# A change to a kernel

A Trainium2 kernel in raw Bass. Each change is traced through the code before it is run; then its result is given, and at the end why.

## The inputs

From the reference program:

~~~python
D_MODEL = 1024
BATCH = 1
SEQ = 1024
DEPTH = 1
ATTN_HEADS = 8
KV_HEADS = 2
Q_PER_KV = ATTN_HEADS // KV_HEADS
HEAD_DIM = 64
D_ATTN = ATTN_HEADS * HEAD_DIM
D_KV = KV_HEADS * HEAD_DIM
WINDOW = 128
BLOCK = 128
NUM_BUCKETS = 32
MAX_DISTANCE = 128
D_SSM = 512
SSM_GROUP = 16
N_SSM_GROUPS = D_SSM // SSM_GROUP
SSM_STATE = 64
N_DIRS = 2
N_BRANCHES = 2
EPS = 1e-6
NEG_INF = -1e30
D_IN = D_ATTN + 2 * D_KV + D_ATTN + 2 * D_SSM + N_BRANCHES * D_MODEL
SPLITS = (D_ATTN,
          D_ATTN + D_KV,
          D_ATTN + 2 * D_KV,
          2 * D_ATTN + 2 * D_KV,
          2 * D_ATTN + 2 * D_KV + D_SSM,
          2 * D_ATTN + 2 * D_KV + 2 * D_SSM)
GRID_W = 64
CTX_LEN = 256
D_RWKV = 512
D_CONV = 512
RWKV_HEAD = 64
RWKV_HEADS = D_RWKV // RWKV_HEAD
CONV_WIDTH = 3
LORA_W = 64
LORA_A = 64
LORA_G = 128
N_EXPERTS = 16
EC_CAPACITY = 2
D_EXPERT = 1024
NORM_EPS = 1e-6
GN_EPS = 64e-5
RWKV_COLS = 3 * D_RWKV + LORA_W + LORA_A + LORA_G
CONV_COLS = 3 * D_CONV
def setup_inputs(seed=0):
    out = dict(first_inputs(seed))
    for name, value in second_inputs(seed + 1).items():
        if name != "x":
            out[name + "_2"] = value
    return out
def setup_inputs(seed=0):
    import zlib
    import numpy as np
    out = dict(_drawn_inputs(seed))
    spreads = {}
    factors = {'norm_gain': 8.0,
     'b_gate': 8.0,
     'attn_sink': 8.0,
     'rel_bias_table': 2.845,
     'ssm_a_re': 64.0,
     'ssm_a_im': 40.56,
     'ssm_log_dt': 40.432,
     'ssm_b_re': 54.728,
     'ssm_b_im': 53.576,
     'ssm_c_re': 53.4,
     'ssm_c_im': 53.264,
     'b_glu': 8.0,
     'ctx_2': 16.882,
     'c_ctx_2': 23.427,
     'norm1_g_2': 5.202,
     'norm2_g_2': 35.408,
     'w_lora_up_2': 64.0,
     'a0_2': 2.703,
     'k_k_2': 43.808,
     'k_a_2': 4.899,
     'gn_g_2': 180.909,
     'gn_b_2': 200.0,
     'final_g_2': 7.427,
     'w0_2': 3.311}
    for name, (base, spread) in spreads.items():
        noise = np.random.default_rng([zlib.crc32(name.encode()), seed]).standard_normal(out[name].shape)
        drawn = base * np.exp(spread * noise) if base else spread * noise
        out[name] = __import__('jax').numpy.asarray(drawn.astype(out[name].dtype))
    for name, factor in factors.items():
        out[name] = (out[name] * factor).astype(out[name].dtype)
    return out
~~~

## The kernel

This version passes the check below. Parts that the changes do not touch are left out, as marked.

~~~python
import concourse.bass as bass
from concourse import mybir
from concourse.alu_op_type import AluOpType as ALU
from contextlib import ExitStack
from itertools import product
f32 = mybir.dt.float32
u32 = mybir.dt.uint32
f32r = mybir.dt.float32r
ACT = mybir.ActivationFunctionType
AX = mybir.AxisListType
ds = bass.ds
P = 128
S = 1024
D = 1024
# ... lines 15 to 17 left out
HD, PAIRS = 64, 4
NEG = -1e30
PJ_FREE, PJ_Q, PJ_K, PJ_V, PJ_ZA, PJ_ZS, PJ_N = 2, 2, 6, 7, 8, 12, 16
GC, GN, ST = 16, 32, 64
# ... lines 22 to 25 left out
GP = PG // 2
# ... lines 27 to 46 left out
class Phase:
# ... lines 48 to 58 left out
    def ps(self, name, shape):
        return self.ctx.enter_context(self.nc.psum_tensor(f"{self.name}_{name}", shape, f32))
# ... lines 61 to 63 left out
def load_constants(nc, name, loads):
    with Phase(nc, name) as ph:
        loaded = ph.sem("loaded")
        with nc.Block() as block:
            @block.sync
            def _(sp):
                for dst, src in loads:
                    sp.dma_start(dst, src).then_inc(loaded, 16)
                sp.wait_ge(loaded, 16 * len(loads))
def split_weights(nc, pool, me, passed, raw, hi, lo, done):
    me.step(nc.gpsimd.tensor_copy(hi, raw))
    hold(pool, passed)
    nc.gpsimd.tensor_tensor(lo, raw, hi.bitcast(f32), ALU.subtract).then_inc(done, 1)
# ... lines 77 to 82 left out
def project_main(nc, T, I, parts, pj, rot, kept):
# ... lines 84 to 87 left out
    with Phase(nc, "pr") as ph:
# ... lines 89 to 122 left out
        with nc.Block() as block:
            @block.sync
            def _(sp):
                def load(n):
                    if n:
                        sp.wait_ge(q["w_split"], n)
                    sp.dma_start(w[:], I["w_main"][n]).then_inc(q["w_loaded"], 16)
# ... lines 130 to 135 left out
            def _(pool):
                for n in range(BLOCKS):
                    pool.wait_ge(q["w_loaded"], 16 * n + 16)
# ... lines 139 to 144 left out
            def _(pe):
                def turned(a, r):
                    pe.wait_ge(q["bv_ready"], 2 * a + r + 1)
                    pe.wait_ge(q["v_ready"], 2 * a + r)
                    for d in range(DG):
                        last = nc.tensor.transpose(pv[:, d // 4, (d % 4) * P:(d % 4 + 1) * P], bv[:, r, d].rearrange("p t c -> p (t c)"), T.ident[:])
                    last.then_inc(q["v_turned"], 1)
                def taps(a):
                    pe.wait_ge(q["ca_ready"], a + 1)
                    pe.wait_ge(q["kern_ready"], 2 * a)
                    def tap(d, gp, e, r, where, ks, stop):
                        half, dg = slice(e * ST, (e + 1) * ST), d * GP + gp
# ... lines 157 to 182 left out
            def _(act):
                def evacuate(n):
                    act.wait_ge(summed[0], n + 1)
                    vacant(act, n)
                    nc.scalar.activation(pj[:, PJ_FREE + n, halves[0]], acc[:, 2 * (n % 2), :], ACT.Copy).then_inc(evacuated[0], 1)
                def stage(a, r):
                    act.wait_ge(q["v_turned"], 2 * a + r + 1)
                    if a:
                        act.wait_ge(q["v_stored"], 16 * 2 * a)
                    nc.scalar.activation(vst[:, r].rearrange("p (b x) -> p b x", b=2), pv[:], ACT.Copy).then_inc(q["v_ready"], 1)
                    act.wait_ge(q["v_ready"], 2 * a + r + 1)
# ... lines 194 to 222 left out
            def _(dve):
# ... lines 224 to 234 left out
                def evacuate():
# ... lines 236 to 238 left out
                    V.tensor_copy(pj[:, PJ_FREE + n, halves[1]], acc[:, 2 * (n % 2) + 1, :]).then_inc(evacuated[1], 1)
# ... lines 240 to 287 left out
                tb = pj[:, 0:2, :].rearrange("p r (k q c) -> p (r k) q c", k=2, c=GC)
# ... lines 289 to 298 left out
                def inputs(a):
# ... lines 300 to 302 left out
                    for r in range(2):
                        if a:
                            dve.wait_ge(q["v_turned"], 2 * a - 1 + r)
# ... lines 306 to 344 left out
                row, col = rot.row, rot.col
                one = [s(10).unsqueeze(2), s(9).unsqueeze(2)]
                unit(one, 1)
                for n in range(3):
                    src = one if n == 0 else [row[:, r, :, n:n + 1] for r in range(2)]
                    cmul([row[:, r, :, n + 1:n + 2] for r in range(2)], 1, src, src)
                for r in range(2):
                    me.mark(V.tensor_copy(row[:, r, :, 1:2], row[:, r, :, 3:4]))
                    me.mark(V.memset(row[:, r, :, 0:1], 1.0 - r))
                    me.mark(V.memset(col[:, r, :, 0:1], 1.0 - r))
                me.wait()
                powers(row, ROW_I)
                unit([row[:, r] for r in range(2)], ROW_I)
                evacuate()
                eighth = [row[:, r, :, 8:9] for r in range(2)]
# ... lines 360 to 363 left out
                while blocks:
                    evacuate()
def attention(nc, T, I, pj, hT, uc, trow_dram, sinks):
    W, KEYS, ITS = I["onehot"].shape[1], 3 * P, 2 * NB
    fill = {0: (2, 0), 1: (2, 1), 2: (3, 0), 3: (3, 1), 5: (4, 0), 6: (4, 1), 7: (5, 0), 8: (5, 1), 10: (6, 0), 11: (6, 1), 12: (7, 0), 13: (7, 1)}
    with Phase(nc, "attn") as ph:
        w = ph.sb("w", [P, KD, 512])
        bias = ph.sb("bias", [P, 8, KEYS])
        oh = ph.sb("oh", [32, W])
        tb = ph.sb("tb", [32, 8])
        mk = ph.sb("mk", [8, W])
        row = ph.sb("row", [8, W])
        vrow = ph.sb("vrow", [P, NB, P])
        sc = ph.sb("sc", [P, 4, 4 * KEYS])
# ... lines 378 to 395 stand in the diff
            @block.sync
            def _(sp):
                sp.dma_start(oh[:], I["onehot"]).then_inc(q["loaded"], 16)
                sp.dma_start(tb[:], I["rel_table"]).then_inc(q["loaded"], 16)
                sp.dma_start(mk[:], I["maskrow"].to_broadcast([8, W])).then_inc(q["loaded"], 16)
                sp.dma_start(w[:], I["w_u"]).then_inc(q["w_loaded"], 16)
                sp.wait_ge(q["masked"], 2)
                sp.dma_start(trow_dram, row[:]).then_inc(q["row_stored"], 16)
                sp.wait_ge(q["row_stored"], 16)
                sp.dma_start(bias[:], bass.AP(trow_dram.tensor, W - (4 * P - 1), [[1, P], [W, 8], [1, KEYS]])).then_inc(q["b_loaded"], 16)
                sp.wait_ge(q["b_loaded"], 16)
# ... lines 407 to 413 stand in the diff
                        nc.gpsimd.tensor_scalar(p[:, h], p[:, h], rec[:, it % 4, h:h + 1], None, ALU.mult).then_inc(q["probs"], 1)
            @block.scalar
            def _(act):
                def u_out(t):
# ... lines 418 to 424 stand in the diff
                    nc.scalar.activation(pT[:, it % 2, 0:nb, :], pP[:, 0:nb, :], ACT.Copy).then_inc(q["evacuated"], 1)
                nc.scalar.activation(pj[:, PJ_K, :], pj[:, PJ_K, :], ACT.Copy, scale=HD ** -0.5).then_inc(q["k_ready"], 1)
                act.wait_ge(q["v_turned"], 1)
                nc.scalar.activation(vrow[:].rearrange("p (b n) c -> p b (n c)", b=2), pP[:, 0:2, :], ACT.Copy).then_inc(q["v_ready"], 1)
                for b in range(8):
                    nc.scalar.activation(pj[:, PJ_ZA + b, :], pj[:, PJ_ZA + b, :], ACT.Silu).then_inc(q["silu_done"], 1)
                    if b in (3, 7):
                        u_out(b // 4)
                for it in range(ITS + 3):
# ... lines 434 to 440 stand in the diff
                            nc.scalar.activation(p[:, h], p[:, h], ACT.Exp, bias=nm[:, it % 4, h:h + 1], accum_out=sm[:, it % 4, h:h + 1]).then_inc(q["expd"], 1)
                        nc.scalar.activation(es[:, it % 4], es[:, it % 4], ACT.Exp).then_inc(q["sink_exp"], 1)
                    if it in fill and fill[it][1]:
                        u_out(fill[it][0])
            @block.tensor
            def _(pe):
                def inputs(t, ks):
                    for k in ks:
                        if k == 0 and t:
                            pe.wait_ge(q["u_ready"], t)
                        last = nc.tensor.matmul(pU[:], tokens[:, k, t, :], w[:, k, :], start=(k == 0), stop=(k == KD - 1))
# ... lines 452 to 472 stand in the diff
                        pe.wait_ge(q["evacuated"], it)
                    else:
                        pe.wait_ge(q["v_ready"], 1)
                    for j in range(nb):
                        for h in range(4):
# ... lines 478 to 494 stand in the diff
                last.then_inc(q["v_turned"], 1)
                pe.wait_ge(q["w_loaded"], 16)
                inputs(0, range(KD))
                inputs(1, range(KD))
                for it in range(ITS + 3):
                    if it < ITS:
                        scores(it)
                    if it in fill:
                        t, part = fill[it]
                        inputs(t, range(4 * part, 4 * part + 4))
                    if it >= 3:
                        values(it - 3)
                    if 2 <= it < ITS + 2:
                        turn(it - 2)
            @block.vector
            def _(dve):
# ... lines 511 to 525 stand in the diff
                    me.mark(V.tensor_tensor(es[:, s], snk, mx[:, s], ALU.subtract))
                    me.step(V.tensor_scalar(nm[:, s], mx[:, s], -1.0, None, ALU.mult))
                    dve.sem_inc(q["shifted"], 1)
                def invert(it):
                    s = it % 4
                    dve.wait_ge(q["expd"], 4 * it + 4)
                    dve.wait_ge(q["sink_exp"], it + 1)
# ... lines 533 to 548 stand in the diff
                        shift(it)
                    if 1 <= it < ITS + 1:
                        invert(it - 1)
                    if it >= 3:
                        gate(it - 3)
def s5(nc, T, uc, I, yT, pj, rot, kept, branch):
    DG = 2 * GP
    W = 2 * DG * NCH
    with Phase(nc, "s5") as ph:
        v = ph.sb("v", [P, 2, DG, P])
        ca = ph.sb("ca", [P, 2, DG, CT + 1, GC])
        wi = ph.sb("wi", [P, PG, CT, GC])
        um = ph.sb("um", [P, 2, PG, P])
        turn = ph.sb("turn", [P, 2, 2, DG, NCH])
        part = ph.sb("part", [P, DG, NCH])
# ... lines 564 to 566 left out
        ma, mb, ws = (pj[:, 2 * i:2 * i + 2, :].rearrange("p r (d n) -> p r d n", n=NCH) for i in range(3))
        pZ = ph.ps("pZ", [P, 4, 512])
        pB = ph.ps("pB", [P, 2, 512])
        pU = ph.ps("pU", [P, 512])
        pF = ph.ps("pF", [P, 512])
        out = pj[:, 6, :].rearrange("p (s n) -> p s n", s=2)
        wb = pj[:, 7, :].rearrange("p (s k n) -> p s k n", s=2, k=4)
        b_loaded = [ph.sem(f"b_loaded{s}") for s in range(2)]
        stored = [ph.sem(f"stored{s}") for s in range(2)]
        names = ("b_summed", "b_ready", "v_loaded", "c_loaded", "u_turned", "u_ready", "zs", "z_used", "x_ready", "y_done", "gelu_done", "y_back", "y_turned", "own", "pown",
                 "zero", "table", "table_used", "decays", "scanned")
        q = {n: ph.sem(n) for n in names}
        sides = (slice(0, GP), slice(GP, DG))
        def rotations(eng, me, a):
            dg = [slice(a * DG + i * GP, a * DG + (i + 1) * GP) for i in range(2)]
# ... lines 582 to 591 left out
        with nc.Block() as block:
            @block.sync
            def _(sp):
# ... lines 595 to 604 left out
                def weights(b):
                    if b >= 2:
                        sp.wait_ge(q["b_summed"], 2 * b - 2)
                    sp.dma_start(wb[:, b % 2], I["w_merge"][b, :, 2 * KD:2 * KD + 4]).then_inc(b_loaded[b % 2], 16)
# ... lines 609 to 646 left out
            def _(act):
# ... lines 648 to 652 left out
                def branches(*units):
                    for u in units:
                        act.wait_ge(q["b_summed"], u + 1)
# ... lines 656 to 693 left out
            def _(pe):
                def branches(*units):
                    for u in units:
                        b, h = u // 2, u % 2
                        if h == 0:
                            pe.wait_ge(b_loaded[b % 2], 16 * (b // 2) + 16)
# ... lines 700 to 703 left out
                        last.then_inc(q["b_summed"], 1)
# ... lines 705 to 723 left out
                def outputs(a):
# ... lines 725 to 728 left out
                    for gp in range(GP):
# ... lines 730 to 732 left out
                        for r in range(2):
                            for d in range(2):
                                for e in range(2):
                                    half, dg = slice(e * ST, (e + 1) * ST), d * GP + gp
# ... lines 737 to 767 left out
            def _(dve):
# ... lines 769 to 772 left out
                flat = lambda m: m.rearrange("p d n -> p (d n)")
# ... lines 774 to 802 left out
def glu(nc, wglu, bglu, yT, pj):
    with Phase(nc, "glu") as ph:
# ... lines 805 to 807 left out
        w_loaded, summed, sig, gated, done = (ph.sem(n) for n in ("w_loaded", "summed", "sig", "gated", "done"))
        todo = [(e, h) for e in range(4) for h in range(2)]
        with nc.Block() as block:
            @block.sync
            def _(sp):
                sp.dma_start(w[:], wglu).then_inc(w_loaded, 16)
            @block.tensor
            def _(pe):
                pe.wait_ge(w_loaded, 16)
# ... lines 817 to 824 left out
            def _(act):
                for n, (e, h) in enumerate(todo):
                    act.wait_ge(summed, n + 1)
                    if n >= 2:
                        act.wait_ge(gated, n - 1)
                    nc.scalar.activation(sg[:, n % 2, :], acc[:, n % 2, :], ACT.Sigmoid, bias=bglu[:, e:e + 1]).then_inc(sig, 1)
            @block.vector
            def _(dve):
                for n, (e, h) in enumerate(todo):
# ... lines 834 to 838 left out
                    nc.vector.tensor_tensor(z, sg[:, n % 2, :], z, ALU.mult).then_inc(gated, 1)
def merge(nc, w_dram, bg, hT, pj, merged, branch):
    with Phase(nc, "merge") as ph:
# ... lines 842 to 849 left out
        w_loaded = [ph.sem(f"w_loaded{s}") for s in range(2)]
        w_used, w_split, split_own, b_loaded, b_used, h_hi, h_lo = (
            ph.sem(n) for n in ("w_used", "w_split", "split_own", "b_loaded", "b_used", "h_hi", "h_lo"))
        a_loaded = ph.sem("a_loaded")
        summed, sig, weighed, done, passed = (ph.sem(n) for n in ("summed", "sig", "weighed", "done", "passed"))
        with nc.Block() as block:
            @block.sync
            def _(sp):
                for b in range(KD):
                    sp.dma_start(merged[:, b, :], branch[b]).then_inc(a_loaded, 16)
                with sp.Fori(0, KD) as b:
                    for s in range(2):
                        sp.wait_ge(w_split, 2 * b + s + 1)
                        sp.dma_start(w[:, s], w_dram[ds(b, 1), :, s * KD:(s + 1) * KD].rearrange("o p k f -> (o p) k f")).then_inc(w_loaded[s], 16)
                    sp.wait_ge(b_used, b + 1)
                    sp.dma_start(wb[:], w_dram[ds(b, 1), :, 2 * KD + 4:3 * KD].rearrange("o p k f -> (o p) k f")).then_inc(b_loaded, 16)
            @block.gpsimd
            def _(pool):
                with pool.Fori(0, KD) as b:
                    for s in range(2):
                        me = Own(pool, split_own, 2 * b + s, 1)
                        pool.wait_ge(w_loaded[s], 16 * b + 16)
# ... lines 872 to 875 left out
            def _(pe):
# ... lines 877 to 880 left out
                with pe.Fori(0, KD) as b:
# ... lines 882 to 890 left out
                    pe.wait_ge(b_loaded, 16 * b + 16)
# ... lines 892 to 899 left out
            def _(act):
                for k in range(KD):
                    nc.scalar.activation(hh[:, k, :], hT[:, k, :], ACT.Copy).then_inc(h_hi, 1)
                with act.Fori(0, KD) as b:
                    for h in range(2):
                        act.wait_ge(summed, 2 * b + h + 1)
                        hold(act, passed)
                        for r in range(2):
                            nc.scalar.activation(sg[:, h, r, :], acc[:, 4 * h + r, :], ACT.Sigmoid,
                                                 bias=bg[:, ds(b + KD * r, 1)]).then_inc(sig, 1)
# ... lines 910 to 924 left out
def out_norm(nc, name, parts, late, w_dram, split, x_dram, gate, gain, y_dram):
    wh, wl = split
    with Phase(nc, name) as ph:
        w = ph.sb("w", [P, 4, D])
        row = ph.sb("row", [P, D])
# ... lines 930 to 939 left out
        w_loaded = [ph.sem(f"w_loaded{s}") for s in range(4)]
# ... lines 941 to 943 left out
        with nc.Block() as block:
            @block.sync
            def _(sp):
# ... lines 947 to 950 left out
                for k in range(KD):
# ... lines 952 to 958 left out
                    sp.dma_start(w[:, k % 4, :], w_dram[:, k, :]).then_inc(w_loaded[k % 4], 16)
                    if k < 2:
                        sp.dma_start(xt[:, k, :], x_dram[k * P:(k + 1) * P, :]).then_inc(x_loaded[k], 16)
                sp.dma_start(row[:], (gate if gate is not None else gain).to_broadcast([P, D])).then_inc(q["row_loaded"], 16)
                for b in range(2, NB):
                    sp.wait_ge(q["added"], b - 1)
                    sp.dma_start(xt[:, b % 2, :], x_dram[b * P:(b + 1) * P, :]).then_inc(x_loaded[b % 2], 16)
            @block.tensor
            def _(pe):
                for b in range(NB):
                    s = b % 2
                    pe.wait_ge(q["s_lo"], NP * (b + 1))
                    if b >= 2:
                        pe.wait_ge(q["added"], b - 1)
# ... lines 973 to 982 left out
            def _(act):
# ... lines 984 to 993 left out
                for k in range(KD):
                    act.wait_ge(w_loaded[k % 4], 16 * (k // 4) + 16)
                    nc.scalar.activation(wh[:, k, :], w[:, k % 4, :], ACT.Copy).then_inc(q["w_hi"], 1)
                put(1)
                for b in range(NB):
# ... lines 999 to 1001 left out
                    if gate is None:
                        act.wait_ge(q["added"], b + 1)
# ... lines 1004 to 1011 left out
            def _(dve):
# ... lines 1013 to 1025 left out
                for b in range(NB):
# ... lines 1027 to 1035 left out
                    if gate is not None:
                        nc.vector.tensor_tensor(yb, a, row[:], ALU.mult).then_inc(q["gated"], 1)
                        dve.wait_ge(q["gated"], b + 1)
                        nc.vector.tensor_tensor(yb, yb, xt[:, s, :], ALU.add).then_inc(q["added"], 1)
                        dve.wait_ge(q["added"], b + 1)
                        dve.sem_inc(q["ready"], 1)
                    else:
                        nc.vector.tensor_tensor(yb, a, xt[:, s, :], ALU.add).then_inc(q["added"], 1)
# ... lines 1044 to 1050 left out
                        nc.vector.tensor_tensor(yb, yb, row[:], ALU.mult).then_inc(q["ready"], 1)
MG, MC = 3, 4
def first_norm(nc, T, I, hT, gain, parts, ring, mod_dram):
    with Phase(nc, "n1") as ph:
# ... lines 1055 to 1059 left out
        bias = ph.sb("bias", [P, 512])
# ... lines 1061 to 1064 left out
        w_loaded = [ph.sem(f"w_loaded{s}") for s in range(8)]
# ... lines 1066 to 1069 left out
        rows = lambda m: slice(32 * m, 32 * m + 2)
        with nc.Block() as block:
            @block.sync
            def _(sp):
# ... lines 1074 to 1077 left out
                def load_w(n):
                    sp.dma_start(ring[:, n], I["ada_w"][n]).then_inc(w_loaded[n], 16)
# ... lines 1080 to 1084 left out
                for m in range(MC):
                    sp.dma_start(bias[rows(m)], I["ada_b"][0, m:m + 1].to_broadcast([2, 512])).then_inc(q["b_loaded"], 16)
# ... lines 1087 to 1090 left out
                for m in range(MC):
                    sp.wait_ge(q["added"], MC)
                    sp.dma_start(mod_dram[:, m * 512:(m + 1) * 512], mod[rows(m)]).then_inc(q["stored"], 16)
# ... lines 1094 to 1130 left out
                        V.tensor_tensor(mod[rows(m)], acc[rows(m)], bias[rows(m)], ALU.add).then_inc(q["added"], 1)
# ... lines 1132 to 1169 left out
def first_block(nc, I, T, xmid, mod_dram):
    with Phase(nc, "b1") as b1:
        pj = b1.sb("pj", [P, PJ_N, S])
        gain = b1.sb("gain", [P, KD])
        sinks = b1.sb("sinks", [P, 8])
# ... lines 1175 to 1189 left out
                parts = [h1.sb(n, [P, KD, S], f32r) for n in ("hi", "lo")]
# ... lines 1191 to 1200 left out
            split = [b1o.sb(n, [P, KD, D], f32r)[:] for n in ("hi", "lo")]
            out_norm(nc, "on", [(merged, KD)], [], I["w_out"], split, I["x"], None, I["final_norm_gain"], xmid)
CTX = 256
TOK = CTX + S
GRID = 64
RB, KB, VB, LB, XB = 0, 4, 8, 12, 13
RW_N = 14
HP = 4
CK = 64
# ... lines 1210 to 1213 left out
def mixer_norms(nc, T, blocks, parts, mod_rows, n1_row, ab, constants):
    N = len(blocks)
    with Phase(nc, "n2") as ph:
# ... lines 1217 to 1220 left out
        rows = ph.sb("rows", [2, 2 * D])
# ... lines 1222 to 1229 left out
        with nc.Block() as block:
# ... lines 1231 to 1243 left out
            def _(act):
                def affine(b):
# ... lines 1246 to 1250 left out
                    for k in range(4, KD):
                        nc.scalar.activation(val[:, b % 2, k, :], pt[:, b % 2, k, :], ACT.Identity, scale=blocks[b][1][:, k:k + 1],
                                             bias=blocks[b][2][:, k:k + 1]).then_inc(q["shifted"], 1)
# ... lines 1254 to 1323 left out
def mixer_projections(nc, w_conv, w_rwkv, hT, taps, bx_dram, mu, cls, pT, c_cols, ada_w, ada_b, mod_dram):
    ORDER, NC = (1, 0, 2), 4
    CONV, TILES = 3 * NC, 3 * NC + RW_N
    cuts = [(0, CTX), (CTX, CTX + 512), (CTX + 512, TOK)]
    with Phase(nc, "sp") as ph:
# ... lines 1329 to 1350 left out
        with nc.Block() as block:
# ... lines 1352 to 1422 left out
            def _(act):
                flat = lambda m: m.rearrange("p c n -> p (c n)")
# ... lines 1425 to 1465 left out
                        V.tensor_tensor(mod[:, m], total[:, m % 2, :], mod[:, m], ALU.add).then_inc(q["added"], 1)
# ... lines 1467 to 1475 left out
                    V.tensor_tensor(cu[:, 1:S + 1], acc[:, 4:6, :].rearrange("p c n -> p (c n)"), bc[:, 1, :], ALU.mult).then_inc(q["gated"], 1)
# ... lines 1477 to 1513 left out
def rwkv_prepare(nc, T, I, pT, nkk, asum, ac_dram, bonus_dram):
    cuts = [(0, 512), (512, 1024), (1024, TOK)]
# ... lines 1516 to 1518 left out
    with Phase(nc, "rp") as ph:
# ... lines 1520 to 1542 left out
        with nc.Block() as block:
# ... lines 1544 to 1650 left out
            def _(dve):
# ... lines 1652 to 1668 left out
                def add(s):
# ... lines 1670 to 1672 left out
                    first = max(CTX - cuts[c][0], 0)
# ... lines 1674 to 1680 left out
                    dve.sem_inc(q["added"], 1)
# ... lines 1682 to 1740 left out
def rwkv_chunks(nc, T, I, pT, nkk, ac_dram, y):
    LEVELS = 5
    with Phase(nc, "rc") as ph:
# ... lines 1744 to 1752 left out
        Z, V_, W = ph.ps("turned", [P, 512]), ph.ps("own_half", [P, 512]), ph.ps("crossing", [P, 2, 512])
        for d in range(2):
            s = {n: ph.sem(f"{n}{d}") for n in names}
            s["loaded"] = [ph.sem(f"loaded{d}{i}") for i in range(2)]
# ... lines 1757 to 1773 left out
        def crossed(d, w=CK):
# ... lines 1775 to 1794 left out
        with nc.Block() as block:
# ... lines 1796 to 1876 left out
                            G.tensor_tensor(b["S"][:], b["sum"][:], b["e_end"][:, 1 - sl].to_broadcast([P, HP, CK]), ALU.mult).then_inc(s["state"], 1)
# ... lines 1878 to 1940 left out
            def _(dve):
                V = nc.vector
                def masked(i, l):
# ... lines 1944 to 1957 left out
                def first(c, sl):
# ... lines 1959 to 2025 left out
            def _(pe):
# ... lines 2027 to 2046 left out
                def turned(out, m):
                    for j in range(HP // 2):
                        pair = slice(2 * j, 2 * j + 2)
# ... lines 2050 to 2117 left out
                def rows(name, i, sl, done):
# ... lines 2119 to 2173 left out
def rwkv_output(nc, T, I, pT, y, bonus_dram, bonus, aT_dram):
    with Phase(nc, "ro") as ph:
# ... lines 2176 to 2191 left out
        with nc.Block() as block:
# ... lines 2193 to 2203 left out
            def _(pe):
# ... lines 2205 to 2221 left out
                def gated(n):
# ... lines 2223 to 2225 left out
                    nc.tensor.matmul(gate[:, n % 2, :], gup[:, b * P:(b + 1) * P], pT[:, XB, CTX + h * 512:CTX + (h + 1) * 512], start=True, stop=True).then_inc(q["gated"], 1)
# ... lines 2227 to 2297 left out
                    V.tensor_tensor(yn, yn, bonus[:, b, hs], ALU.add).then_inc(q["added"], 1)
# ... lines 2299 to 2309 left out
def out_scored(nc, T, I, halves, w_dram, split, x_dram, mod_dram, y_dram, h_dram, scores):
    wh, wl = split
    NP = len(halves)
    with Phase(nc, "o2") as ph:
        w = ph.sb("w", [P, 4, D])
        row = ph.sb("row", [P, D])
# ... lines 2316 to 2331 left out
        w_loaded = [ph.sem(f"w_loaded{s}") for s in range(4)]
# ... lines 2333 to 2335 left out
        with nc.Block() as block:
            @block.sync
            def _(sp):
                def half(i, h):
# ... lines 2340 to 2370 left out
            def _(pe):
# ... lines 2372 to 2379 left out
                def scored(b):
# ... lines 2381 to 2385 left out
                for b in range(NB):
                    s = b % 2
                    pe.wait_ge(q["s_lo"], NP * (b + 1))
                    if b >= 2:
                        pe.wait_ge(q["gated"], b - 1)
# ... lines 2391 to 2407 left out
            def _(act):
# ... lines 2409 to 2418 left out
                for k in range(KD):
                    act.wait_ge(w_loaded[k % 4], 16 * (k // 4) + 16)
# ... lines 2421 to 2423 left out
                for b in range(NB):
# ... lines 2425 to 2427 left out
                    act.wait_ge(q["added"], b + 1)
# ... lines 2429 to 2434 left out
                    if b:
                        act.wait_ge(q["scored"], b)
# ... lines 2437 to 2441 left out
            def _(dve):
# ... lines 2443 to 2457 left out
                for b in range(NB):
# ... lines 2459 to 2465 left out
                    V.tensor_tensor(yb, acc[:, s].rearrange("p h n -> p (h n)"), row[:], ALU.mult).then_inc(q["gated"], 1)
                    dve.wait_ge(x_loaded[s], 16 * (b // 2) + 16)
                    dve.wait_ge(q["gated"], b + 1)
                    V.tensor_tensor(yb, yb, xt[:, s, :], ALU.add).then_inc(q["added"], 1)
# ... lines 2470 to 2475 left out
                    dve.wait_ge(q["added"], b + 1)
# ... lines 2477 to 2480 left out
                dve.wait_ge(q["scored"], NB)
                V.tensor_copy(scores[:], pl[:]).then_inc(q["copied"], 1)
def second_mixer(nc, I, T, xmid, x2, mod_dram, ab, h_dram, scores):
# ... lines 2484 to 2487 left out
    with Phase(nc, "b2") as b2:
# ... lines 2489 to 2499 left out
        with Phase(nc, "b2p") as b2p:
            pT = b2p.sb("pT", [P, RW_N, TOK])
            with Phase(nc, "b2h") as hh:
                hT = [hh.sb(n, [P, KD, TOK], f32r) for n in ("hi", "lo")]
# ... lines 2504 to 2519 left out
CAP = 2 * S // NE
assert CAP == P
MATS, KP = 3, 2
RING = 6
GROUP, PIECES = 4, 1 + 2 * NE
def route(nc, T, I, scores, chosen, weight, ahead):
    with Phase(nc, "rt") as ph:
        tokens = ph.sb("tokens", [P, NB])
        slots = ph.sb("slots", [P, CAP])
# ... lines 2529 to 2546 left out
        with nc.Block() as block:
            @block.sync
            def _(sp):
                for dst, src in ((tokens[:], I["token_numbers"]), (slots[:], I["slot_numbers"].to_broadcast([P, CAP]))):
                    sp.dma_start(dst, src).then_inc(q["loaded"], 16)
# ... lines 2552 to 2554 left out
            def _(act):
                act.wait_ge(q["shifted"], 1)
                nc.scalar.activation(e[:], e[:], ACT.Exp).then_inc(q["expd"], 1)
                act.wait_ge(q["loaded"], 32)
# ... lines 2559 to 2595 left out
            def _(dve):
# ... lines 2597 to 2618 left out
                dve.wait_ge(q["loaded"], 32)
# ... lines 2620 to 2638 left out
def experts(nc, T, I, h_dram, x2, gate_row, chosen, weight, raw, w_loaded, load_part):
    with Phase(nc, "ex") as ph:
# ... lines 2641 to 2648 left out
        row = ph.sb("row", [P, D])
# ... lines 2650 to 2661 left out
        with nc.Block() as block:
            @block.sync
            def _(sp):
                sp.dma_start(row[:], gate_row.to_broadcast([P, D])).then_inc(q["row_loaded"], 16)
# ... lines 2666 to 2687 left out
            def _(pe):
# ... lines 2689 to 2705 left out
                def expert(x, e, more_g, more_x):
# ... lines 2707 to 2715 left out
                    if more_g:
                        pe.wait_ge(q["silu_done"], x + 1)
# ... lines 2718 to 2746 left out
            def _(act):
                def split(n):
                    act.wait_ge(w_loaded[n % RING], 16 * (n // RING) + 16)
# ... lines 2750 to 2764 left out
                for x in range(NE):
                    n0 = 12 * x + 4
                    last = x == NE - 1
                    for j in range(8 if last else 12):
                        if j == 5:
                            act.wait_ge(q["used"], 12 * x if x else 4)
                            nc.scalar.activation(hid[:], G[:], ACT.Silu).then_inc(q["silu_done"], 1)
# ... lines 2772 to 2779 left out
            def _(dve):
# ... lines 2781 to 2788 left out
                def hidden(x):
                    dve.wait_ge(q["used"], 12 * x + 8)
                    dve.wait_ge(q["silu_done"], x + 1)
# ... lines 2792 to 2796 left out
                def weighted(x):
# ... lines 2798 to 2800 left out
                    V.scalar_tensor_tensor(o[:, x % 2, :], O[:], weight[:, x:x + 1], row[:], ALU.mult, ALU.mult).then_inc(q["o_ready"], 1)
# ... lines 2802 to 2825 left out
def final_norm(nc, x_dram, gain, out):
    with Phase(nc, "fin") as ph:
# ... lines 2828 to 2830 left out
        row = ph.sb("row", [P, D])
# ... lines 2832 to 2835 left out
        with nc.Block() as block:
            @block.sync
            def _(sp):
                for b in range(NB):
                    if b == 1:
                        sp.dma_start(row[:], gain.to_broadcast([P, D])).then_inc(q["row_loaded"], 16)
# ... lines 2842 to 2860 left out
            def _(dve):
# ... lines 2862 to 2866 left out
                for b in range(NB):
# ... lines 2868 to 2874 left out
                    V.scalar_tensor_tensor(y[:, b, :], x[:, b, :], st[:, 3, b:b + 1], row[:], ALU.mult, ALU.mult).then_inc(q["ready"], 1)
def build(nc, A, out):
    I = A
    T = Constants()
    with Phase(nc, "all") as top:
# ... lines 2880 to 2890 left out
        with Phase(nc, "ew") as ew:
            raw = ew.sb("raw", [P, RING, KP, D])
            w_loaded = [ew.sem(f"w_loaded{s}") for s in range(RING)]
            def load_part(sp, n):
                mat, x, k = part_of(n)
                src = I[("exp_gate", "exp_up", "exp_down")[mat]]
                sp.dma_start(raw[:, n % RING], src[x, :, k:k + KP, :]).then_inc(w_loaded[n % RING], 16)
            route(nc, T, I, scores, chosen, weight, load_part)
            experts(nc, T, I, h_dram, x2, mod_dram[0:1, 5 * D:6 * D], chosen, weight, raw, w_loaded, load_part)
        final_norm(nc, x2, I["final_g"], out)
    return nc
def tiles_in(w):
    k, n = w.shape
    return w.reshape(k // P, P, n // P, P).transpose(2, 1, 0, 3)
def rows_in(w):
    return w.reshape(w.shape[0] // P, P, w.shape[1]).transpose(1, 0, 2)
def columns(v):
    return v.reshape(-1, P).T
def bucket_rows():
    import numpy as np
    rel = np.arange(-2 * P + 1, 2 * P + P)
    half, exact, far = 16, 8, 128
    n = np.abs(rel)
    f = np.float32
    large = exact + (np.log(np.maximum(n, 1).astype(f) / f(exact)) / f(np.log(far / exact)) * f(half - exact)).astype(np.int32)
    bucket = (rel > 0) * half + np.where(n < exact, n, np.minimum(large, half - 1))
    onehot = (np.arange(32)[:, None] == bucket[None]).astype(f)
    mask = np.where(n <= P, 0.0, NEG).astype(f)[None]
    return onehot[:, ::-1], mask[:, ::-1]
def layout(x):
    import numpy as np
    cat = np.concatenate
    w = x["w_in"][0]
    q, k, v, za, u, zs, g = np.split(w, np.cumsum([512, 128, 128, 512, 512, 512]), axis=1)
    pairs = np.array([[p, p + 4] for p in range(4)]).ravel()
    by_pair = lambda m: m.reshape(D, 8, HD)[:, pairs].reshape(D, 512)
    wba = x["w_branch_attn"][0].reshape(8, HD, D)[pairs].reshape(512, D)
    out = {"x": x["x"][0], "ident": np.eye(P, dtype=np.float32), "norm_gain": columns(x["norm_gain"][0])}
    out["w_main"] = tiles_in(cat([by_pair(q), k, v, by_pair(za), zs], 1))
    out["w_u"] = rows_in(u)
# ... lines 2931 to 2938 stand in the diff
    dt = np.broadcast_to(x["ssm_log_dt"][0][:, :, None], (2, GN, ST))
    abreast = lambda *arrays: np.stack([np.concatenate(list(by_pass(a)), 1) for a in arrays], 1)
    out["s5_lam"] = abreast(x["ssm_a_re"][0], x["ssm_a_im"][0], dt)
    out["s5_b"] = abreast(x["ssm_b_re"][0], x["ssm_b_im"][0])
    turn = lambda a: a.transpose(0, 1, 3, 2)
    out["s5_c"] = abreast(turn(x["ssm_c_re"][0]), turn(x["ssm_c_im"][0]))
    out["ssm_d"] = x["ssm_d"][0].reshape(GN, GC).T
    out["w_glu"] = rows_in(x["w_glu"][0])
    out["w_out"] = rows_in(x["w_out"][0])
    out["final_norm_gain"] = x["final_norm_gain"][None]
    two = {n[:-2]: x[n][0] if x[n].shape[0] == 1 and n != "c_2" else x[n] for n in x if n.endswith("_2")}
    out["c_cols"] = np.stack([columns(x["c_2"][0]), columns(x["c_ctx_2"])], 2)
    out["ada_w"] = two["ada_w"].reshape(KD, P, MG, MC, 512).transpose(2, 0, 1, 3, 4).reshape(MG * KD, P, MC, 512)
    out["ada_b"] = x["ada_b_2"].reshape(MG, MC, 512)
# ... lines 2953 to 2955 left out
    part = np.arange(P)
    out["shift_classes"] = np.stack([part % 4 == c for c in range(4)] + [part % 2 == c for c in range(2)], 1).astype(np.float32)
    out["w_rwkv"] = tiles_in(two["w_in"][:, :RW_N * P])
    out["w_conv"] = tiles_in(two["w_in"][:, RW_N * P:]).reshape(3, 4, P, KD, P).transpose(1, 2, 0, 3, 4)
    out["conv_taps"] = two["conv_w"].reshape(3, 4, P).transpose(2, 1, 0)
    out["lora"] = cat([two["w_lora_up"], two["a_lora_up"]], 1).transpose(1, 0, 2)
    hcols = lambda v: v.reshape(*v.shape[:-1], HP, P)
    out["wa0"] = np.stack([hcols(two["w0"]), hcols(two["a0"])]).transpose(3, 0, 1, 2)
    out["kcols"] = np.stack([hcols(two["k_k"]), hcols(two["k_a"]), hcols(two["r_k"].reshape(512))]).transpose(2, 0, 1)
    out["restart"] = (np.arange(TOK) % CK != 0).astype(np.float32)[None]
    out["heads"] = (np.arange(8)[:, None, None] == 2 * np.arange(HP)[None, :, None] + part[None, None, :] // CK).astype(np.float32)
    out["g_up"] = two["g_lora_up"]
    out["gn_cols"] = np.stack([hcols(two["gn_g"]), hcols(two["gn_b"])]).transpose(2, 0, 1)
    out["w_out2"] = rows_in(two["w_out"])
    out["router_w"] = rows_in(two["router_w"])
    out["token_numbers"] = np.arange(S, dtype=np.float32).reshape(NB, P).T
# ... lines 2972 to 2999 left out
~~~

## The check

Each version is built for the chip and then run in the instruction-level simulator with its race detector on. The run must end, and the outputs must be finite and agree with the reference within bounds. A version can fail by a data race, a semaphore race, a deadlock, NaN or inf, wrong values, a read of memory that it has not written, or a refusal by the build. The simulator fills memory that was never written with NaN and refuses most reads of bytes that still belong to an earlier tile. The race detector takes semaphore waits and drains, with what follows from them, as order. Queue order serves between TensorE's matmuls and transposes, except in the row-tile case below; on another engine it does not order a compute instruction's write after an earlier compute instruction's read, whatever the distance. It also counts as data races, when nothing orders them, two engines on one PSUM bank and 32-partition quadrant, reads included; two matmuls from different row tiles of one tiling mode into one bank and quadrant; and two Pool instructions in which different Q7 cores both read or both write the same 16 partitions, the cores being counted from each operand's start partition. A wait on an engine's compute instruction covers its earlier compute instructions. Most reads of SBUF or PSUM bytes last written under another tensor's name are refused, padding included.

## Change 1, to the kernel above

~~~diff
--- before.py
+++ after.py
@@ -378,18 +378,21 @@
         pT = ph.sb("pT", [P, 2, 3, 512])
         st = ph.sb("st", [P, 6, 4, 4])
         mx, nm, es, sm, den, rec = (st[:, i] for i in range(6))
-        pS = ph.ps("pS", [P, 3, 512])
+        pS = ph.ps("pS", [P, 2, 1024])
         pP = ph.ps("pP", [P, 3, 512])
-        pV = ph.ps("pV", [P, 512])
+        pV = [pS[:, s, 6 * P:] for s in range(2)]
         pU = ph.ps("pU", [P, 512])
         names = ("loaded", "w_loaded", "b_summed", "masked", "row_stored", "b_loaded", "k_ready", "v_turned", "v_ready", "silu_done", "scored", "added",
                  "own", "shifted", "expd", "sink_exp", "inverted", "probs", "turned", "evacuated", "summed", "gated", "u_summed", "u_ready")
         q = {n: ph.sem(n) for n in names}
         tokens = hT[:, :, :].rearrange("p k (n t) -> p k t n", t=CT)
         def window(it):
-            n, g = it // 2, it % 2
+            n, pair = it // 2, it % 2
             lo, hi = max(n - 1, 0), min(n + 2, NB)
-            return n, g, slice(g * HD, (g + 1) * HD), lo, hi - lo
+            return n, pair, lo, hi - lo
+        half = [slice(g * HD, (g + 1) * HD) for g in range(2)]
+        def spans(nb):
+            return [(0, 0, 2 * P), (1, 2 * P, 4 * P)] if nb == 2 else [(0, 0, 3 * P), (1, 3 * P, 4 * P), (1, 4 * P, 6 * P)]
         flat = lambda m: m.rearrange("p b x -> p (b x)")
         heads_of = lambda m, nb: m[:, 0:4 * nb * P].rearrange("p (h k) -> p h k", h=4)
         with nc.Block() as block:
@@ -407,7 +410,7 @@
             @block.gpsimd
             def _(pool):
                 for it in range(ITS):
-                    n, g, half, lo, nb = window(it)
+                    n, pair, lo, nb = window(it)
                     p = heads_of(sc[:, it % 4], nb)
                     pool.wait_ge(q["inverted"], it + 1)
                     for h in range(4):
@@ -418,7 +421,7 @@
                     act.wait_ge(q["u_summed"], t + 1)
                     nc.scalar.activation(uc[:, :, :, t, :].rearrange("p a g c -> p (a g) c"), pU[:].rearrange("p (g c) -> p g c", c=GC), ACT.Copy).then_inc(q["u_ready"], 1)
                 def p_out(it):
-                    n, g, half, lo, nb = window(it)
+                    n, pair, lo, nb = window(it)
                     act.wait_ge(q["turned"], it + 1)
                     if it >= 2:
                         act.wait_ge(q["summed"], it - 1)
@@ -434,7 +437,7 @@
                     if it >= 3:
                         p_out(it - 3)
                     if it < ITS:
-                        n, g, half, lo, nb = window(it)
+                        n, pair, lo, nb = window(it)
                         p = heads_of(sc[:, it % 4], nb)
                         act.wait_ge(q["shifted"], it + 1)
                         for h in range(4):
@@ -452,21 +455,20 @@
                     if ks[-1] == KD - 1:
                         last.then_inc(q["u_summed"], 1)
                 def scores(it):
-                    n, g, half, lo, nb = window(it)
+                    n, pair, lo, nb = window(it)
                     if it:
                         pe.wait_ge(q["added"], it)
                     else:
                         pe.wait_ge(q["masked"], 2)
                         pe.wait_ge(q["k_ready"], 1)
-                    for h in range(4):
-                        a, e = h * nb * P, (h + 1) * nb * P
-                        cuts = [a] + [c for c in (512, 1024) if a < c < e] + [e]
-                        for x, y in zip(cuts, cuts[1:]):
-                            last = nc.tensor.matmul(flat(pS[:])[:, x:y], pj[half, PJ_Q + h, n * P:(n + 1) * P],
-                                                    pj[half, PJ_K, lo * P + x - a:lo * P + y - a], start=True, stop=True)
+                    for h, x, y in spans(nb):
+                        for g in range(2):
+                            first = (lo - h * nb) * P
+                            last = nc.tensor.matmul(pS[:, g, x:y], pj[half[g], PJ_Q + 2 * pair + h, n * P:(n + 1) * P],
+                                                    pj[half[g], PJ_K, first + x:first + y], start=True, stop=True)
                     last.then_inc(q["scored"], 1)
                 def turn(it):
-                    n, g, half, lo, nb = window(it)
+                    n, pair, lo, nb = window(it)
                     p = heads_of(sc[:, it % 4], nb)
                     pe.wait_ge(q["probs"], 4 * it + 4)
                     if it:
@@ -478,17 +480,19 @@
                             last = nc.tensor.transpose(pP[:, j, h * P:(h + 1) * P], p[:, h, j * P:(j + 1) * P], T.ident[:])
                     last.then_inc(q["turned"], 1)
                 def values(it):
-                    n, g, half, lo, nb = window(it)
+                    n, pair, lo, nb = window(it)
                     pe.wait_ge(q["evacuated"], it + 1)
                     if it >= 2:
                         pe.wait_ge(q["gated"], it - 1)
                     for j in range(nb):
-                        last = nc.tensor.matmul(pV[half, :], vrow[:, lo + j, half], pT[:, it % 2, j, :], start=(j == 0), stop=(j == nb - 1))
+                        for g in range(2):
+                            last = nc.tensor.matmul(pV[it % 2][half[g], :], vrow[:, lo + j, half[g]], pT[:, it % 2, j, 2 * g * P:2 * (g + 1) * P],
+                                                    start=(j == 0), stop=(j == nb - 1))
                     last.then_inc(q["summed"], 1)
                 pe.wait_ge(q["loaded"], 48)
                 for i in range(2):
                     a, b = i * 512, min(W, i * 512 + 512)
-                    last = nc.tensor.matmul(pS[0:8, i, 0:b - a], tb[:], oh[:, a:b], start=True, stop=True)
+                    last = nc.tensor.matmul(pS[0:8, 0, a:b], tb[:], oh[:, a:b], start=True, stop=True)
                 last.then_inc(q["b_summed"], 1)
                 for n in range(NB):
                     last = nc.tensor.transpose(pP[:, n // 4, (n % 4) * P:(n % 4 + 1) * P], pj[:, PJ_V, n * P:(n + 1) * P], T.ident[:])
@@ -511,15 +515,15 @@
                 V = nc.vector
                 me = Own(dve, q["own"])
                 def shift(it):
-                    n, g, half, lo, nb = window(it)
+                    n, pair, lo, nb = window(it)
                     s, p = it % 4, heads_of(sc[:, it % 4], nb)
-                    snk = sinks[:, g * 4:g * 4 + 4]
+                    snk = sinks[:, pair * 4:pair * 4 + 4]
                     first = P if n == 0 else 0
                     dve.wait_ge(q["scored"], it + 1)
                     if it >= 4:
                         dve.wait_ge(q["turned"], it - 3)
-                    V.tensor_tensor(p, flat(pS[:])[:, 0:4 * nb * P].rearrange("p (h k) -> p h k", h=4),
-                                    bias[:, g * 4:g * 4 + 4, ::-1][:, :, first:first + nb * P], ALU.add).then_inc(q["added"], 1)
+                    V.tensor_tensor(p.rearrange("p (g h) k -> p g h k", g=2), pS[:, :, 0:2 * nb * P].rearrange("p g (h k) -> p g h k", h=2),
+                                    bias[:, pair * 4:pair * 4 + 4, ::-1][:, :, first:first + nb * P].rearrange("p (g h) k -> p g h k", g=2), ALU.add).then_inc(q["added"], 1)
                     dve.wait_ge(q["added"], it + 1)
                     me.step(V.tensor_reduce(mx[:, s], p, AX.X, ALU.max))
                     me.step(V.tensor_tensor(mx[:, s], mx[:, s], snk, ALU.max))
@@ -533,16 +537,16 @@
                     me.step(V.tensor_tensor(den[:, s], sm[:, s], es[:, s], ALU.add))
                     V.reciprocal(rec[:, s], den[:, s]).then_inc(q["inverted"], 1)
                 def gate(it):
-                    n, g, half, lo, nb = window(it)
+                    n, pair, lo, nb = window(it)
                     dve.wait_ge(q["summed"], it + 1)
                     if it == 0:
                         dve.wait_ge(q["silu_done"], PAIRS)
-                    z = pj[half, PJ_ZA:PJ_ZA + PAIRS, n * P:(n + 1) * P]
-                    V.tensor_tensor(z, pV[half, :].rearrange("p (h q) -> p h q", q=P), z, ALU.mult).then_inc(q["gated"], 1)
+                    z = pj[:, PJ_ZA + 2 * pair:PJ_ZA + 2 * pair + 2, n * P:(n + 1) * P]
+                    V.tensor_tensor(z, pV[it % 2].rearrange("p (h q) -> p h q", q=P), z, ALU.mult).then_inc(q["gated"], 1)
                 dve.wait_ge(q["b_summed"], 1)
                 for i in range(2):
                     a, b = i * 512, min(W, i * 512 + 512)
-                    V.tensor_tensor(row[:, a:b], pS[0:8, i, 0:b - a], mk[:, a:b], ALU.add).then_inc(q["masked"], 1)
+                    V.tensor_tensor(row[:, a:b], pS[0:8, 0, a:b], mk[:, a:b], ALU.add).then_inc(q["masked"], 1)
                 dve.wait_ge(q["b_loaded"], 16)
                 for it in range(ITS + 3):
                     if it < ITS:
@@ -2931,8 +2935,9 @@
     out["w_merge"] = cat([tiles_in(g[:, :D]), tiles_in(g[:, D:]), tiles_in(wba), tiles_in(x["w_branch_ssm"][0])], 2)
     out["b_gate"] = columns(x["b_gate"][0])
     out["b_glu"] = columns(x["b_glu"][0])
-    out["attn_sink"] = x["attn_sink"]
-    out["rel_table"] = x["rel_bias_table"]
+    slots = np.arange(8).reshape(2, 2, 2).transpose(1, 0, 2).ravel()
+    out["attn_sink"] = x["attn_sink"][:, slots]
+    out["rel_table"] = x["rel_bias_table"][:, slots]
     out["onehot"], out["maskrow"] = bucket_rows()
     by_pass = lambda a: a.reshape(2, PASSES, GP, 2, ST, *a.shape[3:]).transpose(
         1, 3, 4, 0, 2, *range(5, a.ndim + 2)).reshape(PASSES, P, 2 * GP, *a.shape[3:])
~~~

### Trace

1. Hunks in order.
- Allocation: `pS` goes from [P,3,512] to [P,2,1024]; `pV` becomes two views `pS[:, s, 768:1024]`; `window` returns `pair`; `half` and `spans` are new.
- Pool, `p_out`, the ACT loop and `turn`: unpacking only.
- `scores`: matmuls alternate g, writing `pS[:, g, x:y]`; semaphores `added`, `scored`.
- `values`: writes `pV[it % 2][half[g], :]`; semaphores `evacuated`, `gated`, `summed`.
- Bias-row matmul and its DVE read: `pS[0:8, 0, a:b]`.
- `shift`: 4-D add from `pS[:, :, 0:2*nb*P]`; sinks and bias taken by pair.
- `gate`: reads `pV[it % 2]` on 128 partitions, writes two `pj` blocks.
- `layout`: heads of sink and table permuted by `slots`.

2. PSUM space. `pS` is 2×1024×4 = 8192 bytes, `pP` 6144, `pU` 2048: 16384 bytes per partition, exactly the eight banks, as before (6144+6144+2048+2048). Banks of `pS`: B0 = g0 columns 0-511, B1 = g0 512-1023, B2 = g1 0-511, B3 = g1 512-1023. `pV[0]` lies in the upper half of B1 and `pV[1]` in the upper half of B3. The placement fits.

3. `spans`. For nb=2: (0,0,256) and (1,256,512), all in B0/B2. For nb=3: (0,0,384), (1,384,512) in B0/B2 and (1,512,768) in B1/B3. No output crosses a bank. Key columns for n=1 (lo=0, nb=3), h=1: first = -384, so 0:128 and 128:384, the whole window. For n=7 (lo=6, nb=2), h=1: first = 512, columns 768:1024, in range.

4. Row tiles in `scores`. g=0 reads partitions 0-63 and writes B0/B1; g=1 reads 64-127 and writes B2/B3. Each bank only ever sees one row tile of this mode. `values` contracts over 128 partitions, a different tiling mode, and writes disjoint quadrants for the two g. The bias-row matmul (K=32) is ordered before `scores(0)` through `b_summed` and `masked` 2. No row-tile conflict arises.

5. Head mapping. slots = [0,1,4,5,2,3,6,7]. `pj` block `PJ_Q + 2*pair + h`, half g, holds head 2·pair+h+4g. The slot pair·4+g·2+h gives, for pair 0: 0,1,4,5, and for pair 1: 2,3,6,7, which matches. `pT` columns 2g·128 to 2(g+1)·128 hold slots (g,0),(g,1); the output on `half[g]`, columns (h q), matches `pj[:, PJ_ZA+2*pair+h]`. The values line up.

6. Accumulation bits in `values`. The g=0 group writes quadrants 0-1 and the g=1 group quadrants 2-3 of one bank. The Trainium skill, "PSUM — Partial Sum Buffer", states that a first matmul clears bits only in the quadrants it writes, so the two interleaved groups are independent. No `scores` matmul stands between them on PE. A later `scores` start clears bits in B1/B3 but leaves data, so `gate` still reads the sums.

7. Program order. ITS = 16 (NB = S/P = 8). PE at loop trip i: `scores(i)`, `inputs`, `values(i-3)`, `turn(i-2)`. DVE at trip i: `shift(i)`, `invert(i-1)`, `gate(i-3)`. nb=3 for it = 2 to 13. The new hazard is that scores and `pV` now share B1 and B3, with PE writing and DVE reading. The same skill page says a different address in the same bank and quadrant still collides, and the check counts it.

8. Is `values(i-3)` ordered against the add of `shift(i)`? Trip 3: PE runs `scores(3)` (waits `added` 3), increments `scored` to 4, then `values(0)` writes B1 columns 768-1023, all four quadrants. DVE `shift(3)` waits `scored` 4 and, with nb=3, reads `pS[:, :, 0:768]`, which covers B0 to B3 on all partitions. The waits of `values(0)`: `pe.wait_ge(q["evacuated"], 1)` only. `evacuated` 1 comes from `p_out(0)`, after `turned` 1, from `turn(0)` at PE trip 2, after `probs` 4, `inverted` 1, that is `invert(0)` at DVE trip 1. That covers `shift(1)` at most. PE's own `added` 3 covers the add of `shift(2)`. `inputs(3, 4..7)` in between has no k == 0 and so no wait. Nothing places `values(0)` after the add of `shift(3)`.

9. The opposite direction. `shift(3)` waits only `scored` 4, raised before `values(0)` in PE order; the `turned` wait applies from it ≥ 4. DVE first waits `summed` 1 in `gate(0)`, after `shift(3)`. So the PE write of B1 and the DVE read of B1 are unordered in both directions: two engines on one bank and quadrant.

10. Middle trip 8: `values(5)` writes B3 after `evacuated` 6 and `gated` 4. `gated` 4 is `gate(3)` at DVE trip 6, covering `shift(6)`; `added` 8 covers `shift(7)`. `shift(8)` waits `scored` 9 and `turned` 5, the latter from `turn(4)` at PE trip 6. The pair stays unordered, as on every trip from 3 to 13. At trips 14 and 15, nb=2 and `shift` reads only B0/B2, so those trips are clear.

11. Second pair: `gate(i-3)` against `scores(i+1)`. `gate(0)` reads B1 at DVE trip 3, after `shift(3)`. `scores(4)` waits `added` 4, raised by the add in `shift(3)`, which precedes `gate(0)`, and writes B1 columns 512-767 on all partitions. `gate(0)` waits `summed` 1 only, raised before `scores(4)`. This is another unordered bank sharing, met just after the one of step 9.

12. Address-level reuse of `pV`. `values(it)` waits `gated` it-1, so `gate(it-2)`, the last reader of the same slot, is complete; `gate(it)` waits `summed` it+1. That reuse is closed. `scores(it)` against `shift(it-1)` is closed by `added`.

13. Bias row. `bucket_rows` gives W = 384+255 = 639; i=1 writes columns 512:639 in B1, i=0 writes B0. DVE waits `b_summed` 1, raised on the last matmul, and reads the same ranges. All reads of `pS` by `shift` fall on columns that `spans` has written, and `pV` is written fully under the name `pS` before `gate`.

14. Legality and counts. The add has three free dimensions and one PSUM input; `gate` has one PSUM and one SBUF input, both from partition 0. `silu_done` 4 covers blocks `PJ_ZA` to `PJ_ZA+3`. No wait or increment count changed, so no new cycle or semaphore ambiguity appears.

15. Weighing. Indices, head permutation, space and counts hold. The placement of `pV` inside B1 and B3 leaves two unordered PE/DVE pairs on one bank and quadrant. The missing order does not depend on the schedule. The first is `values(0)` writing B1 while `shift(3)` reads it; `scores(4)` against `gate(0)` follows. The forecast is a reported data race, a PSUM bank conflict at trip 3 of the attention loop.

Verdict before the run: it fails with a data race (chance of passing: 4 in 100).

### Result

The version failed with a data race.

~~~text
PsumBankConflict: PSUM bank conflict (core 0): PE WRITE(attn_pS) and the earlier DVE READ(attn_pS) both use PSUM bank 1, partitions 0-31, and nothing orders them: the earlier instruction is DVE instruction #311 and engine PE is only synchronized with DVE instructions through #308.
Prior Instruction I-2915 : DVE TensorTensor wait:S[attn_scored]>=4 out=[dt.float32@attn_sc_set+4608:[[6144, 128], [1, 1536]]] in=[dt.float32@attn_pS_set:[[2048, 128], [1024, 2], [1, 768]], dt.float32@attn_bias_set+1919:[[3072, 128], [384, 4], [-1, 384]]] op=AluOpType.add  update:S[attn_added]++1
Current Instruction I-2434 :  PE Matmult wait:S[attn_evacuated]>=1 out=[dt.float32@attn_pS_set+768:[[2048, 64], [1, 256]]] in=[dt.float32@attn_pT_set:[[3072, 128], [1, 256]], dt.float32@attn_vrow_set:[[1024, 128], [1, 64]]] start_tensor_calc=True stop_tensor_calc=False tile_size=(128, 64) tile_position=(0, 0) 
~~~

## Trying a fix

Step 8 found it: I-2915, DVE #311, is the add of `shift(3)`; I-2434 is `values(0)`, writing `attn_pS` at 768 in bank 1 with DVE known only through #308. While `pV` stays inside banks 1 and 3, a repair must supply that order, and step 11's between `gate` and the next `scores`.

~~~diff
--- before.py
+++ after.py
@@ -459,4 +459,6 @@
                     if it:
                         pe.wait_ge(q["added"], it)
+                        if it >= 4:
+                            pe.wait_ge(q["gated"], it - 3)
                     else:
                         pe.wait_ge(q["masked"], 2)
@@ -483,4 +485,5 @@
                     n, pair, lo, nb = window(it)
                     pe.wait_ge(q["evacuated"], it + 1)
+                    pe.wait_ge(q["added"], min(it + 4, ITS))
                     if it >= 2:
                         pe.wait_ge(q["gated"], it - 1)
~~~

`values(i-3)` now follows the add of `shift(i)`, and `scores(i+1)` follows `gate(i-3)`, so banks 1 and 3 pass between PE and DVE in order. The new risk is a deadlock. `scored` rises before `values` waits for `added`, and `gate(i-3)` needs only work up to trip i, so no cycle closes; `min` caps the count at the 16 adds. PSUM space is unchanged. A fault hidden behind the first race remains the main doubt. Chance of passing: 90 in 100.

The patched version passed the check.

The run confirms that the patched version is free of the reported race and of any deadlock; it was not run on a chip. The patch cures the fault, but neither hunk was tested alone, so the need for the `gated` wait rests on the code, as step 11 gives it, and not on a run. It gives up the overlap of `values(i-3)` with the add and of `gate(i-3)` with the next scores. By the code, limiting the new waits to PE loop trips whose `scores` have nb=3 would also serve, since nb=2 scores stay in B0/B2 (not run).

## Why change 1 failed

The rule comes from the message and from the Trainium skill, "PSUM — Partial Sum Buffer": two engines may not use one bank and quadrant at once, even on disjoint columns. Before the change `pV` was a separate tensor in its own bank, so neither pair needed a wait. A chip would be harmed whenever the two accesses overlap, because that page reports status 1004 and mostly wrong data for colliding reads (not run).

The trace in hindsight. The forecast was right. Steps 8 and 9 decided it.

Step 8 is false in "That covers `shift(1)` at most". ACT waits for `shifted` 3 on its trip 2, before `p_out(0)`, so `evacuated` 1 covers all of `shift(2)`. It still does not cover `shift(3)`.

Step 11 is false in "`gate(0)` waits `summed` 1 only". It also waits for `silu_done` 4, which does not order it against `scores(4)`. No run reported that pair; the patched version orders it along with the first.

Step 2 assumed that `pS` starts on a bank boundary, which agrees with the bank in the message. NB = 8, used from step 3 on, was inferred, since its definition is left out.

To carry over. When a matmul output is moved into the unused columns of another PSUM tensor, compute its bank and list every engine that touches that bank. Each cross-engine pair on one bank and quadrant needs an order from waits or drains, direct or through other instructions, even on disjoint columns.
